# A change to a kernel

A Trainium2 kernel in raw Bass. Each change is traced through the code before it is run; then its result is given, and at the end why.

## The inputs

From the reference program:

~~~python
D_MODEL = 1024
BATCH = 1
SEQ = 512
DEPTH = 2
DEC_BATCH = 1
DEC_SEQ = 64
PAST_LEN = 1024
CHUNK = 64
HEAD_DIM = 64
A_HEADS = 4
A_WIDTH = A_HEADS * HEAD_DIM
A_BAND_CHUNKS = 8
A_WINDOW = A_BAND_CHUNKS * CHUNK
REL_MAX = 128
REL_SIZE = REL_MAX + CHUNK
B_HEADS = 8
B_WIDTH = B_HEADS * HEAD_DIM
Q_BLOCK = 128
C_GROUPS = 4
C_GROUP_W = 64
C_WIDTH = C_GROUPS * C_GROUP_W
C_CHUNK = 128
N_BRANCH = 3
P_TOTAL = 3 * A_WIDTH + 3 * B_WIDTH + B_HEADS + 2 * C_WIDTH + N_BRANCH * D_MODEL
D_FF = 2752
FFN_RES = 0.5
N_MOD = 9
RMS_EPS = 1e-6
NEG_INF = -1e30
FORGET_BIAS_INIT = 3.0
kernel_name = "hybrid_streaming_encoder_step"
_drawn_inputs = setup_inputs
def setup_inputs(seed: int = 0) -> dict:
    key = jax.random.key(seed)
    ks = jax.random.split(key, 26)
    def nrm(k, shape, s=1.0):
        return jax.random.normal(k, shape, jnp.float32) * s
    a_rows = min(A_WINDOW, PAST_LEN)
    return {
        "x_prompt": nrm(ks[0], (BATCH, SEQ, D_MODEL)),
        "x_sample": nrm(ks[1], (DEC_BATCH, DEC_SEQ, D_MODEL)),
        "c_prompt": nrm(ks[2], (BATCH, D_MODEL)),
        "c_sample": nrm(ks[3], (DEC_BATCH, D_MODEL)),
        "cache_a_k": nrm(ks[4], (DEPTH, DEC_BATCH, a_rows, A_HEADS, HEAD_DIM)),
        "cache_a_v": nrm(ks[5], (DEPTH, DEC_BATCH, a_rows, A_HEADS, HEAD_DIM)),
        "cache_b_k": nrm(ks[6], (DEPTH, DEC_BATCH, PAST_LEN, B_HEADS, HEAD_DIM)),
        "cache_b_v": nrm(ks[7], (DEPTH, DEC_BATCH, PAST_LEN, B_HEADS, HEAD_DIM)),
        "cache_b_logf": jax.nn.log_sigmoid(FORGET_BIAS_INIT + nrm(ks[8], (DEPTH, DEC_BATCH, PAST_LEN, B_HEADS))),
        "w_ada": nrm(ks[9], (DEPTH, D_MODEL, N_MOD * D_MODEL), 0.5 * D_MODEL ** -0.5),
        "b_ada": nrm(ks[10], (DEPTH, N_MOD * D_MODEL), 0.02),
        "norm_g": 1.0 + nrm(ks[11], (DEPTH, 6, D_MODEL), 0.01),
        "ffn_w1": nrm(ks[12], (DEPTH, 2, D_MODEL, 2 * D_FF), D_MODEL ** -0.5),
        "ffn_w2": nrm(ks[13], (DEPTH, 2, D_FF, D_MODEL), D_FF ** -0.5),
        "w_in": nrm(ks[14], (DEPTH, D_MODEL, P_TOTAL), D_MODEL ** -0.5),
        "b_forget": FORGET_BIAS_INIT + nrm(ks[15], (DEPTH, B_HEADS), 0.1),
        "b_gate": nrm(ks[16], (DEPTH, N_BRANCH * D_MODEL), 0.02),
        "a_rel_bias": nrm(ks[17], (DEPTH, A_HEADS, REL_SIZE), 0.5),
        "c_vnorm_g": 1.0 + nrm(ks[18], (DEPTH, C_WIDTH), 0.01),
        "c_spatial_w": nrm(ks[19], (DEPTH, C_GROUPS, C_CHUNK, C_CHUNK), C_CHUNK ** -0.5),
        "c_spatial_b": 1.0 + nrm(ks[20], (DEPTH, C_GROUPS, C_CHUNK), 0.1),
        "w_br_a": nrm(ks[21], (DEPTH, A_WIDTH, D_MODEL), A_WIDTH ** -0.5),
        "w_br_b": nrm(ks[22], (DEPTH, B_WIDTH, D_MODEL), B_WIDTH ** -0.5),
        "w_br_c": nrm(ks[23], (DEPTH, C_WIDTH, D_MODEL), C_WIDTH ** -0.5),
        "w_out": nrm(ks[24], (DEPTH, D_MODEL, D_MODEL), D_MODEL ** -0.5),
    }
def setup_inputs(seed=0):
    import zlib
    import numpy as np
    out = dict(_drawn_inputs(seed))
    spreads = {}
    factors = {'cache_b_logf': 46.388,
     'norm_g': 5.156,
     'b_gate': 8.0,
     'a_rel_bias': 3.011,
     'c_vnorm_g': 22.884,
     'cache_b_v': 3.444,
     'b_forget': 4.128}
    for name, (base, spread) in spreads.items():
        noise = np.random.default_rng([zlib.crc32(name.encode()), seed]).standard_normal(out[name].shape)
        drawn = base * np.exp(spread * noise) if base else spread * noise
        out[name] = jnp.asarray(drawn.astype(out[name].dtype))
    for name, factor in factors.items():
        out[name] = (out[name] * factor).astype(out[name].dtype)
    return out
~~~

## The kernel

This version passes the check below. Parts that the changes do not touch are left out, as marked.

~~~python
import itertools
import numpy as np
import concourse.bass as bass
from concourse import mybir
F32 = mybir.dt.float32
F32R = mybir.dt.float32r
ACT = mybir.ActivationFunctionType
ALU = mybir.AluOpType
AXX = mybir.AxisListType.X
P = 128
D_MODEL = 1024
SEQ = 512
DEC = 64
TOK = SEQ + DEC
HALF = TOK // 2
DEPTH = 2
PAST = 1024
A_WIN = 512
HD = 64
# ... lines 20 to 24 left out
KD = D_MODEL // P
KF = -(-D_FF // P)
N_MOD = 9
# ... lines 28 to 35 left out
TWINS = UNITS // 2
# ... lines 37 to 49 left out
ALIGN = 128
GAP = 512
TRI = 3 * KD
CHUNK_TILES = KD
CHUNK_COLS = CHUNK_TILES * P
# ... lines 55 to 61 stand in the diff
assert 2 * TAIL == P
CHUNKS = [("f1a", F1_CHUNKS), ("f2a", KF), ("tri", 3 * (NP + 1)), ("uc", 2), ("gate", 4 * KD), ("out", KD),
          ("f1b", F1_CHUNKS), ("f2b", KF)]
NORMED = 5
F1_GROUPS = KF - 2 - JOINS
TRI_PAIRS = [0, 1, 2] + [(g + T + 1) % 2 for T in range(1, NP + 1) for g in range(3)]
GROUPS = [("f1a", F1_GROUPS, F1_GROUPS), ("f2a", KD // 2, KD // 2), ("tri", TRI_PAIRS.count(0), TRI_PAIRS.count(1)), ("uc", 1, 1),
          ("gate", 3 * KD, 3 * KD), ("out", 4, 3), ("f1b", F1_GROUPS, F1_GROUPS), ("f2b", KD // 2, KD // 2)]
N_MODS = DEPTH * N_MOD
FIRST_MODS = (1, 0)
# ... lines 72 to 80 stand in the diff
    half, units, at = 0, [], {}
    for stage, first, second in ADA_STAGES:
        at[stage] = len(units)
        for part, mods in ((0, first), (1, second)) if first else ():
            half ^= part
            units += [(stage, half, m * KD + t) for m in mods for t in range(KD)]
    at[None] = len(units)
    return units, at
# ... lines 89 to 113 stand in the diff
    return {1: (1, 1), 2: (1, 2), 3: (1, 2), 5: (1, 1), 6: (1, 2), 7: (1, 2)}.get(m, (0, 0))
def running(counts):
    at, base = [0] * (len(counts[0]) - 1), {}
    for name, *n in counts:
        base[name] = tuple(at)
        at = [x + y for x, y in zip(at, n)]
# ... lines 120 to 123 left out
def chunk(l, ph, i):
    return l * CHUNK_N + CHUNK_AT[ph][0] + i
def raw_loads(c):
    i = c % CHUNK_N
    for at in (chunk(0, "f1a", f1_chunk(JOIN0)), chunk(0, "f1b", f1_chunk(JOIN0))):
        if at <= i < at + 4 * JOINS:
            return (1, 1, 2, int(i - at < 4 * JOINS - 4))[(i - at) % 4]
    return 1
def raw_landed(c):
    return 16 * sum(raw_loads(k) for k in range(c % SLOTS, c + 1, SLOTS))
def join_bank(i, j):
    return (7 * (i - JOIN0) + j + 4) % 8
def joined_index(ab, i):
    return (ab == "b") * JOINS + i - JOIN0
def chunk_cols(c):
    return GATE_COLS if c % CHUNK_N == chunk(0, "tri", GATE_AT) else CHUNK_COLS
def f2_tiles(o):
# ... lines 141 to 149 left out
BANDS_AT = 2
# ... lines 151 to 162 left out
H_GROUPS = ((0, 1), (1, 2), (2, 4), (4, 6), (6, 8))
# ... lines 164 to 188 left out
def is_last(l, j):
    return l == DEPTH - 1 and j == 2
# ... lines 191 to 194 left out
        self.sem = nc.alloc_semaphore(name)
        self.per_layer, self.slots, self.step = per_layer, slots, step
    def done(self, l, n):
        return (l * self.per_layer + n + 1) * self.step + self.slots
# ... lines 199 to 213 left out
    for at in (17, 21, 14, 5, 3, 2, 22, 18, 10, 7, 6):
# ... lines 215 to 219 left out
    done, end = STAGE_ENDS[st - 1] if st else LEAD, st * TRI + (part + 1) * KD
    for step, n in enumerate(stage_work(st)):
# ... lines 222 to 250 left out
def build_program(nc, ins, outs):
    arena = [(nc.sbuf_base + 31) // 32 * 32]
    def sb(name, shape, dt=F32, at=None):
        n = int(np.prod(shape[1:])) * 4
        if at is None and n >= ALIGN * SLOTS:
            arena[0] = (arena[0] + ALIGN - 1) // ALIGN * ALIGN
        if at is None:
            at = arena[0]
            arena[0] += (n + 31) // 32 * 32
# ... lines 260 to 265 stand in the diff
    w_lo = sb("w_lo", [P, SLOTS, CHUNK_COLS], F32R)
    w_in = sb("w_raw", [P, SLOTS, CHUNK_COLS], at=w_at)
# ... lines 268 to 273 stand in the diff
    const = sb("const", [P, NCONST, P])
    x_at = arena[0]
# ... lines 276 to 278 left out
    arena[0] = xl_at + KD * XW * 4
# ... lines 280 to 295 left out
    big = arena[0] + (ALIGN - arena[0]) % (2 * ALIGN)
    hid_hi = sb("hid_hi", [P, KF, TOK], F32R, at=big)
    hid_lo = sb("hid_lo", [P, KF - 1, TOK], F32R, at=big + KF * TOK * 4)
    sil = sb("sil", [P, KF, TOK], at=big)
# ... lines 300 to 309 stand in the diff
    start_bands = sb("start_bands", [P, TOK], at=big + 5 * TOK * 4)
    first_at = big + 7 * TOK * 4
    ada_first = sb("ada_first", [P, 4, KD, ADA_K], at=first_at)
# ... lines 313 to 327 left out
    at = [att]
# ... lines 329 to 362 left out
    ps = nc.alloc_psum_tensor("ps", [P, 8, 512], F32)
    pair = [ps[:, 2 * p:2 * p + 2, 0:HALF] for p in range(4)]
    sum_y = [ps[:, bank, 0:HALF] for bank in (4, 7)]
    def shifted(p):
        return ps[:, 2 * p + 1, HALF:HALF + SH]
    ada_out = [ps[:, bank, 0:ADA_K] for bank in (5, 6)]
    start_ps = ps[:, 5:7, 0:HALF]
    first_ps = [ps[:, 7, i * P:(i + 1) * P] for i in range(4)]
    first_turn = [ps[:, 1, i * P:(i + 1) * P] for i in range(4)]
    score = [ps[:, 4, :], ps[:, 5, :]]
    turned = ps[:, 6, :]
    f_sum = ps[:, 4, P:2 * P]
    def sample_score(e):
        return score[e] if e < 2 else turned
# ... lines 377 to 382 stand in the diff
    f_sample = nc.dram_tensor("f_sample", (DEPTH, B_HEADS, DEC), F32, kind="Internal").ap()
    def two(ap):
# ... lines 385 to 387 left out
    S = lambda *a, **k: Signal(nc, *a, **k)
    raw_full = [S(f"raw_full{s}", 0, step=16) for s in range(SLOTS)]
    hi_ready = S("hi_ready", 0)
    lo_ready = S("lo_ready", 0)
    chunk_done = S("chunk_done", 0)
# ... lines 393 to 399 stand in the diff
    c_rows_out = S("c_rows_out", 0, step=16)
    c_half_in = S("c_half_in", 0, step=16)
# ... lines 402 to 412 left out
    part_taken = S("part_taken", 2 * JOINS)
    joined = S("joined", 2 * JOINS * 7)
    sil_half = S("sil_half", 2 * JOINS)
    hid_joined = S("hid_joined", 2 * JOINS)
    t_sum = S("t_sum", 2 * 4)
    t_high = S("t_high", 2 * 4)
# ... lines 419 to 443 left out
    h_ready = S("h_ready", 6 * len(H_GROUPS))
# ... lines 445 to 510 left out
    def h_index(j, b, k):
        return (j * 2 + b) * len(H_GROUPS) + next(i for i, (k0, k1) in enumerate(H_GROUPS) if k0 <= k < k1)
    def shifts(l, n):
        at = (l * N_MOD + 3 * n) * KD
        return ada_all[:, at:at + KD, :]
    def following(l, j):
        return (l, j + 1) if j < 2 else (l + 1, 0)
# ... lines 518 to 523 left out
    def _(sp):
# ... lines 525 to 534 left out
        def row_of(name, index):
            return ins[name][index:index + 1, :, :].rearrange("a p n -> (a p) n")
        def mixer_inputs(l):
            sp.wait_ge(ada_used.sem, ada_used.done(0, ADA_ENDS[l, "f2a"] - 1))
# ... lines 539 to 548 left out
        def load(l, ph, i, src, index):
            c = chunk(l, ph, i)
            if c >= SLOTS:
                sp.wait_ge(chunk_done.sem, chunk_done.done(0, c - SLOTS))
# ... lines 553 to 555 left out
        def load_joined(l, ab, i):
# ... lines 557 to 564 left out
            for v, parts in enumerate(loads):
                slot = (c + v) % SLOTS
                sp.wait_ge(chunk_done.sem, chunk_done.done(0, c + v - SLOTS))
                spare_read(l, ab, c + v)
                if parts is None:
                    sp.dma_start(w_in[:, slot, :].rearrange("p (a n) -> p a n", a=2),
                                 ins["f1"][at:at + 2, :, 0:n].rearrange("a p n -> p a n")
                                 ).then_inc(raw_full[slot].sem, 16)
                else:
                    for to, src in parts:
                        sp.dma_start(w_in[:, slot, to:to + n], src).then_inc(raw_full[slot].sem, 16)
        def spare_read(l, ab, c):
            i, v = divmod(c - SLOTS - chunk(l, "f1" + ab, f1_chunk(JOIN0)) - 3, 4)
            if v == 0 and 0 <= i < JOINS - 1:
                sp.wait_ge(w_sum.sem, w_sum.done(l, 4 * (joined_index(ab, JOIN0) + i + 1) + 2))
        def load_f1(l, ab, i):
# ... lines 581 to 584 left out
                return
            else:
                halves = (0, 1)
# ... lines 588 to 593 stand in the diff
            sp.dma_start(tail_ug[TAIL:P, :], tail_gu[0:TAIL, :]).then_inc(tail_in.sem, 16)
        first_ada(*FIRST_PARTS[0])
        for l in range(DEPTH):
# ... lines 597 to 605 left out
            for name, out in (("cache_a_k", "roll_k"), ("cache_a_v", "roll_v")):
                sp.dma_start(outs[out][l:l + 1, :, :], ins[name][l:l + 1, DEC:A_WIN, :]).then_inc(roll_out.sem, 16)
            for i in range(KF):
# ... lines 609 to 614 stand in the diff
                    mixer_inputs(l)
            for i in (0, 1):
                load(l, "uc", i, ins["uc"], l * 2 + i)
# ... lines 618 to 621 left out
            for i in range(KF):
                load_f1(l, "b", i)
            for i in range(KF):
# ... lines 625 to 630 stand in the diff
                sp.dma_start(outs["h"][:, k0:k1, columns(b)], h[:, k0:k1, columns(b)]).then_inc(out_h.sem, 16)
    @block.tensor
    def _(pe):
        credits(pe, [prob_turned, o_summed])
        mm, turn_in = nc.tensor.matmul, nc.tensor.transpose
        def split_tile(out, c, t, hi, lo, cols, first, last, halves=BOTH):
# ... lines 637 to 655 left out
        def whole_chunk(l, ph, i, p, group, hi, lo, cols, gate=None):
# ... lines 657 to 663 left out
            r.then_inc(chunk_done.sem, 1)
        def chunk_pair(l, ph, i, pairs, cols, ab):
# ... lines 666 to 668 left out
            for k in range(KD):
                for s in (0, 1):
                    r = split_tile(pairs[s], c + s, k, x_hi[:, k, :], x_lo[:, k, :], cols, k == 0, k == KD - 1)
                    if k == KD - 1:
                        r.then_inc(chunk_done.sem, 1)
                if k < KD - 1:
                    r.then_inc(x_read.sem, 1)
        def joined_pair(l, ab, i):
            ph, n = "f1" + ab, joined_index(ab, i)
            c = chunk(l, ph, f1_chunk(i))
            def part(j, v, half, hi, lo):
                slot, bank = (c + v) % SLOTS, join_bank(i, j)
                for k in range(half_k):
                    at = (half * half_k + k) * P
                    wh, wl = w_hi[:, slot, at:at + P], w_lo[:, slot, at:at + P]
                    for m, (w, moved) in enumerate(((wh, hi(k)), (wh, lo(k)), (wl, hi(k)))):
                        r = mm(ps[:, bank, 0:HALF], w, moved, start=k == 0 and m == 0,
                               stop=k == half_k - 1 and m == 2)
                return r
# ... lines 688 to 694 stand in the diff
            if i == JOIN0:
                pe.wait_ge(hid_ready.sem, hid_ready.done(l, (ab == "b") * (NORMED + 1) + NORMED - 1))
            else:
                pe.wait_ge(joined.sem, joined.done(l, 7 * (n - 1) + 4))
# ... lines 699 to 701 left out
            part(1, 0, 1, *t_block(2)).then_inc(chunk_done.sem, 1)
# ... lines 703 to 706 left out
            part(3, 1, 1, *t_block(3)).then_inc(chunk_done.sem, 1)
# ... lines 708 to 712 left out
            part(5, 2, 1, *x_block(half_k, 0)).then_inc(chunk_done.sem, 1)
            chunk_ready(c + 3)
            if i == JOIN0:
                pair_free(l, ph, 1, f1_group(1, JOIN1))
            else:
                pe.wait_ge(joined.sem, joined.done(l, 7 * (n - 1) + 5))
            part(6, 3, 0, *x_block(half_k, 1)).then_inc(chunk_done.sem, 1)
        def x_half(l, ph, s, k, b):
            return split_tile(s, chunk(l, ph, s), k, x_hi[:, k, :], x_lo[:, k, :], moving, k == 0, k == KD - 1, (b,))
        def sum_of_y(l, j, b):
            pe.wait_ge(y_added.sem, y_added.done(l, last_piece(j, b)))
# ... lines 724 to 744 left out
        def x_tiles(l, ph, n, b, group, ks):
            for k in ks:
                pe.wait_ge(x_ready.sem, x_ready.done(l, x_index(n, b, k)))
                for s in group:
                    r = x_half(l, ph, s, k, b)
                    if b and k == KD - 1:
                        r.then_inc(chunk_done.sem, 1)
# ... lines 752 to 801 left out
        def first_ada(i):
            m, half = FIRST_PARTS[i]
# ... lines 804 to 813 left out
        def ffn(l, ab, n):
# ... lines 815 to 819 left out
            whole_chunk(l, ph, 3, 1, 1, x_hi, x_lo, moving,
                        gate=(lambda t: t == BANDS_AT and sum_of_h(*((l, n - 1) if n else (l - 1, 2))))
# ... lines 822 to 830 left out
            for i in range(NORMED, KF):
                if JOIN0 <= i < JOIN1:
                    joined_pair(l, ab, i)
                    continue
                if i == JOIN1:
                    pe.wait_ge(joined.sem, joined.done(l, 7 * joined_index(ab, JOIN1 - 1) + 5))
                whole_chunk(l, ph, f1_chunk(i), 0, f1_group(0, i), x_hi, x_lo, split_columns,
                            gate=x_is_full if i == NORMED else None)
                if i < KF - 1:
                    whole_chunk(l, ph, f1_chunk(i) + 1, 1, f1_group(1, i), x_hi, x_lo, split_columns)
            ph = "f2" + ab
            at = 0 if ab == "a" else KF + KD
            for o in range(KD - 1):
                p, group = y_pair(n, o)
                pair_free(l, ph, p, group)
                for t in f2_tiles(o):
# ... lines 847 to 856 left out
                    if t % CHUNK_TILES == CHUNK_TILES - 1:
                        r.then_inc(chunk_done.sem, 1)
# ... lines 859 to 863 left out
            for b in BOTH:
                for t in f2_tiles(o):
# ... lines 866 to 877 left out
                    if b and t % CHUNK_TILES == CHUNK_TILES - 1:
                        r.then_inc(chunk_done.sem, 1)
            if is_last(l, n):
                last_sum_of_y(l, n)
        def out_products(l):
            for i in range(KD - 3):
                whole_chunk(l, "out", i, *y_pair(1, i), m_hi, m_lo, split_columns,
                            gate=(lambda t: pe.wait_ge(prod_lo.sem, prod_lo.done(l, KF + t))) if i == 0 else None)
# ... lines 886 to 948 left out
        def before_pairs(l):
# ... lines 950 to 981 left out
            for T in (0, 1):
                for n, hh in itertools.product(range(4), (0, 1)):
                    g, rows = 2 * T + hh, slice(HD * hh, HD * hh + HD)
                    mm(ps[rows, 5 + T, n * P:(n + 1) * P], v_tok_c[:, n, g * HD:(g + 1) * HD], w_mix[:, g, :],
                       start=True, stop=True)
                for hh in (0, 1):
                    g, rows = 2 * T + hh, slice(HD * hh, HD * hh + HD)
# ... lines 989 to 992 left out
        def stage(l, st, cached, seg0, work):
            base = st * UNITS
            def scores(pair_no, e=0):
                _, i, m, _, _, segs = unit_shape(2 * pair_no, cached)
# ... lines 997 to 1005 left out
                for hh in (0, 1):
                    rows = slice(hh * HD, hh * HD + HD)
# ... lines 1008 to 1015 left out
            def turn(u):
                hh, i, m, nk, nb, _ = unit_shape(u, cached)
# ... lines 1018 to 1037 left out
            def weigh(pair_no):
                n, u = st * TWINS + pair_no, 2 * pair_no
                _, i, m, nk, nb, _ = unit_shape(u, cached)
# ... lines 1041 to 1045 left out
                for b in range(nb):
                    w = min(P, nk - b * P)
                    for hh in (0, 1):
                        cols = slice(hh * HD, hh * HD + HD)
# ... lines 1050 to 1111 left out
        def merge(l):
            for m in range(KD):
# ... lines 1114 to 1124 left out
                for t0, t1, p, group in ((0, 2, 1, 1), (2, 6, 0, 2), (6, 8, 1, 2)):
# ... lines 1126 to 1128 left out
                    r.then_inc(branch_done.sem if t1 < KD else chunk_done.sem, 1)
# ... lines 1130 to 1147 left out
    def _(act):
        credits(act, [prob_t_ready, acc_free[0]])
        A, copy = nc.scalar.activation, nc.scalar.copy
        begun = [0]
        def split_hi():
# ... lines 1153 to 1161 left out
            copy(w_hi[:, c % SLOTS, :], w_in[:, c % SLOTS, :]).then_inc(hi_ready.sem, 1)
        def high_of_joined(l, ab, i, v):
            c = begun[0]
            assert c == chunk(l, "f1" + ab, f1_chunk(i) + v)
            begun[0] += 1
            act.wait_ge(w_sum.sem, w_sum.done(l, 4 * joined_index(ab, i) + (0, 1, 3, 2)[v]))
            n = CHUNK_COLS if v < 3 else CHUNK_COLS // 2
# ... lines 1169 to 1175 stand in the diff
        def joined_parts(l, ab, i):
            ph, n = "f1" + ab, joined_index(ab, i)
            act.wait_ge(half_done.sem, half_done.done(l, 3 * n))
            copy(sil[:, i, columns(0)], ps[:, join_bank(i, 0), 0:HALF]).then_inc(part_taken.sem, 1)
            if i > JOIN0:
                high_of_joined(l, ab, i, 2)
            if i == JOIN0:
                act.wait_ge(acc_free[1].sem, acc_free[1].done(l, GROUP_AT[ph][1] + f1_group(1, i - 1)))
                copy(hid_hi[:, i - 1, :], hid[:, i - 1, :]).then_inc(prod_hi.sem, 1)
# ... lines 1185 to 1192 left out
            act.wait_ge(joined.sem, joined.done(l, 7 * n + 6))
# ... lines 1194 to 1196 left out
        def chunk_over(l, ph, i):
            act.wait_ge(chunk_done.sem, chunk_done.done(0, chunk(l, ph, i)))
        def ffn_up(l, ab):
            ph, at = "f1" + ab, (0 if ab == "a" else KF + KD)
            mine, first = (0, 0) if ab == "a" else (NORMED + 1, 3)
# ... lines 1202 to 1211 left out
            for i in range(NORMED):
                if i == 1 and not l and ab == "a":
                    split_hi()
                if i < 2:
                    act.wait_ge(g_scaled.sem, g_scaled.done(l, first + i))
                elif i < NORMED - 1:
                    act.wait_ge(acc_free[0].sem, acc_free[0].done(l, GROUP_AT[ph][0] + f1_group(0, i)))
                else:
# ... lines 1220 to 1223 left out
                    act.wait_ge(g_scaled.sem, g_scaled.done(l, first + 2))
# ... lines 1225 to 1227 left out
                act.wait_ge(hid_ready.sem, hid_ready.done(l, mine + i))
                copy(hid_hi[:, i, :], hid[:, i, :]).then_inc(prod_hi.sem, 1)
# ... lines 1230 to 1234 left out
                elif i == 2:
                    split_hi()
                    for k in range(KD // 2, KD):
# ... lines 1238 to 1243 stand in the diff
                if JOIN0 <= i < JOIN1:
                    joined_parts(l, ab, i)
# ... lines 1246 to 1255 left out
                act.wait_ge(chunk_done.sem, chunk_done.done(0, chunk(l, ph, f1_chunk(i))))
# ... lines 1257 to 1263 left out
                copy(hid_hi[:, i, :], hid[:, i, :]).then_inc(prod_hi.sem, 1)
# ... lines 1265 to 1268 left out
            act.wait_ge(hid_ready.sem, hid_ready.done(l, mine + NORMED))
            copy(hid_hi[:, KF - 1, :], tail_hid[:, :]).then_inc(prod_hi.sem, 1)
# ... lines 1271 to 1369 left out
        def ffn_down(l, ab, j):
# ... lines 1371 to 1380 left out
            def half(b, o):
# ... lines 1382 to 1389 left out
        def out_down(l):
# ... lines 1391 to 1393 left out
            def half(b, i):
# ... lines 1395 to 1464 left out
        def stage(l, st, cached, seg0, o_tile, last):
# ... lines 1466 to 1470 left out
            def expo(u):
                hh, i, m, nk, nb, _ = unit_shape(u, cached)
# ... lines 1473 to 1476 left out
            def take_turned(u):
                hh, i, m, nk, nb, _ = unit_shape(u, cached)
# ... lines 1479 to 1499 left out
            def take_o(pair_no):
                _, i, m, _, _, _ = unit_shape(2 * pair_no, cached)
# ... lines 1502 to 1551 left out
        for half in (0, 1):
# ... lines 1553 to 1581 left out
    def _(dve):
        credits(dve, [acc_free[1], y_added, scores_taken, o_taken])
        V = nc.vector
        begun = [0]
        def split_lo():
# ... lines 1587 to 1600 left out
            V.tensor_tensor(w_lo[:, s, :], w_in[:, s, :], w_hi[:, s, :], ALU.subtract).then_inc(lo_ready.sem, 1)
        def low_of_joined(l, ab, i, v):
# ... lines 1603 to 1606 left out
            dve.wait_ge(w_sum.sem, w_sum.done(l, 4 * joined_index(ab, i) + (1, 3, 3, 3)[v]))
            dve.wait_ge(hi_ready.sem, hi_ready.done(0, c))
            V.tensor_tensor(w_lo[:, s, 0:n], w_in[:, s, 0:n], w_hi[:, s, 0:n], ALU.subtract).then_inc(lo_ready.sem, 1)
        def low_of_t(l, ab, order):
# ... lines 1611 to 1617 stand in the diff
            c = chunk(l, ph, f1_chunk(i))
            s1, u2 = sil[:, i, columns(0)], sil[:, i, columns(1)]
            c21, u3 = hid[:, i, columns(0)], hid[:, i, columns(1)]
            if part == 0:
                dve.wait_ge(part_taken.sem, part_taken.done(l, n))
                dve.wait_ge(half_done.sem, half_done.done(l, 3 * n + 1))
                out, base, j = u2, s1, 2
            elif part == 1:
                dve.wait_ge(chunk_done.sem, chunk_done.done(0, c))
                dve.wait_ge(joined.sem, joined.done(l, 7 * n))
                out, base, j = u3, u2, 1
            elif part == 2:
                dve.wait_ge(chunk_done.sem, chunk_done.done(0, c + 1))
                dve.wait_ge(joined.sem, joined.done(l, 7 * n + 1))
# ... lines 1632 to 1635 left out
            elif part == 4:
                dve.wait_ge(joined.sem, joined.done(l, 7 * n + 2))
                out, base, j = u3, u3, 4
            elif part == 5:
                dve.wait_ge(chunk_done.sem, chunk_done.done(0, c + 2))
                out, base, j = s1, s1, 5
            else:
                dve.wait_ge(chunk_done.sem, chunk_done.done(0, c + 3))
                dve.wait_ge(joined.sem, joined.done(l, 7 * n + 3))
                out, base, j = u2, u2, 6
            V.tensor_tensor(out, base, ps[:, join_bank(i, j), 0:HALF], ALU.add if part else ALU.subtract
                            ).then_inc(joined.sem, 1)
        def product_of_joined(l, ab, i):
            n = joined_index(ab, i)
            dve.wait_ge(sil_half.sem, sil_half.done(l, n))
            dve.wait_ge(joined.sem, joined.done(l, 7 * n + 4))
            V.scalar_tensor_tensor(out=hid[:, i, :], in0=hid[:, i, :], scalar=-1.0, in1=sil[:, i, :],
                                   op0=ALU.mult, op1=ALU.mult).then_inc(hid_joined.sem, 1)
        def low_of_hid(l, ab, i):
            dve.wait_ge(prod_hi.sem, prod_hi.done(l, (0 if ab == "a" else KF + KD) + i))
            V.tensor_tensor(hid_lo[:, i, :], hid[:, i, :], hid_hi[:, i, :], ALU.subtract).then_inc(prod_lo.sem, 1)
# ... lines 1657 to 1683 left out
        def ada(l, ph, n):
            for u in range(modulated[0], min(modulated[0] + n, ADA_ENDS[l, ph])):
# ... lines 1686 to 1696 stand in the diff
        def modulated_all(l, ph):
            assert modulated[0] == ADA_ENDS[l, ph], (l, ph, modulated[0])
        def ffn_up(l, ab):
            ph, at = "f1" + ab, (0 if ab == "a" else KF + KD)
            mine, first = (0, 0) if ab == "a" else (NORMED + 1, 3)
            if l or ab == "b":
                norm_of_h(*((l, 1) if ab == "b" else (l - 1, 2)))
            for i in range(NORMED):
                if i == 0:
# ... lines 1706 to 1712 left out
                    dve.wait_ge(chunk_done.sem, chunk_done.done(0, chunk(l, ph, 3)))
# ... lines 1714 to 1717 left out
                elif i < NORMED - 1:
                    if i == 3:
                        dve.wait_ge(chunk_done.sem, chunk_done.done(0, chunk(l, ph, 6)))
# ... lines 1721 to 1724 left out
                    dve.wait_ge(chunk_done.sem, chunk_done.done(0, chunk(l, ph, 2 * i + 1)))
# ... lines 1726 to 1728 left out
                else:
# ... lines 1730 to 1733 left out
                    dve.wait_ge(chunk_done.sem, chunk_done.done(0, chunk(l, ph, 2 * i + 1)))
# ... lines 1735 to 1737 left out
                dve.wait_ge(sil_ready.sem, sil_ready.done(l, mine + i))
# ... lines 1739 to 1743 left out
                if i == 1:
                    dve.wait_ge(chunk_done.sem, chunk_done.done(0, chunk(l, ph, 4)))
# ... lines 1746 to 1752 left out
            for i in range(NORMED, KF - 1):
# ... lines 1754 to 1756 left out
                if i == NORMED:
# ... lines 1758 to 1761 left out
                    low_of_t(l, ab, 3)
                    low_of_joined(l, ab, JOIN0, 1)
# ... lines 1764 to 1770 stand in the diff
                if i == JOIN0 - 1:
                    low_of_joined(l, ab, JOIN0, 3)
                else:
# ... lines 1774 to 1780 stand in the diff
            dve.drain()
            dve.sem_inc(tail_made.sem, 1)
            split_lo()
            modulated_all(l, ph)
            dve.wait_ge(sil_ready.sem, sil_ready.done(l, mine + NORMED))
# ... lines 1786 to 1788 left out
            V.tensor_tensor(upper, tail_hid[TAIL:P, :], upper, ALU.subtract).then_inc(prod_lo.sem, 1)
# ... lines 1790 to 1812 left out
        def low_shift(l, n, index):
            dve.wait_ge(shift_high.sem, index)
# ... lines 1815 to 1826 stand in the diff
            if not is_last(l, j):
                low_shift(*following(l, j), shift_high.done(l, j))
# ... lines 1829 to 1835 left out
        def norm_of_y(l, j, b, step):
            cols, n = columns(b), (2 * j + b) * 3 + step
# ... lines 1838 to 1855 left out
        def scale_z(l, j, b, i):
            k0, k1 = H_GROUPS[i]
            r1 = rms[:, R1:R1 + 1, columns(b)].to_broadcast((P, k1 - k0, HALF))
            if i == 0:
                dve.wait_ge(y_norm_step.sem, y_norm_step.done(l, (2 * j + b) * 3 + 2))
# ... lines 1861 to 1866 stand in the diff
        def x_low(l, n, b, k):
            dve.wait_ge(x_high.sem, x_high.done(l, x_index(n, b, k)))
            for _, g, part in spans((b,)):
# ... lines 1870 to 1981 left out
        def ada_add(i):
            m, half = FIRST_PARTS[i]
            dve.wait_ge(ada_turned.sem, ada_turned.done(0, i))
            k0 = m * KD + half * KD // 2
            mine = ada_all[:, k0:k0 + KD // 2, :]
# ... lines 1987 to 1998 left out
        def fold_pre(l, n):
            for g in (0, 1):
                V.scalar_tensor_tensor(out=pre_scale[:, n, :, g], in0=modulation(l, 3 * n + 1, g), scalar=1.0,
                                       in1=norm_g[:, l, 2 * n, :], op0=ALU.add, op1=ALU.mult)
            dve.drain()
# ... lines 2004 to 2153 left out
        def stage(l, st, cached, seg0, o_tile, last):
# ... lines 2155 to 2214 left out
            def take_o(pair_no):
                _, i, m, _, _, _ = unit_shape(2 * pair_no, cached)
                n, cols = st * TWINS + pair_no, slice(i * P, i * P + m)
# ... lines 2218 to 2268 left out
                    dve.wait_ge(chunk_done.sem, chunk_done.done(0, chunk(l, "gate", 4 * m + br)))
# ... lines 2270 to 2286 left out
                dve.wait_ge(chunk_done.sem, chunk_done.done(0, chunk(l, "gate", 4 * m + 3)))
# ... lines 2288 to 2351 left out
    def _(pool):
        pool.sem_inc(kv_free.sem, kv_free.slots)
        def dma(dst, src, signal):
            nc.gpsimd.dma_start(dst, src).then_inc(signal.sem, 16)
        def row_of(name, index):
            return ins[name][index:index + 1, :, :].rearrange("a p n -> (a p) n")
# ... lines 2358 to 2363 left out
        def sum_of_w(l, ab, i, order):
# ... lines 2365 to 2374 left out
            elif order == 2:
                pool.wait_ge(w_sum.sem, w_sum.done(l, at + 1))
                pool.wait_ge(chunk_done.sem, chunk_done.done(0, c + 3 - SLOTS))
# ... lines 2378 to 2384 left out
        def t_sums(l, ab):
            n = (ab == "b") * 4
            pool.wait_ge(x_full_made.sem, x_full_made.done(l, (ab == "b") * KD + KD - 1))
            x00, x01 = x_full[:, 0:half_k, columns(0)], x_full[:, 0:half_k, columns(1)]
# ... lines 2389 to 2399 stand in the diff
            t_sums(l, ab)
            for i in range(JOIN0, JOIN1):
# ... lines 2402 to 2404 left out
        def ada_loads(l, ph, begin=0, end=None):
            first, last = ADA_AT[l, ph], ADA_ENDS[l, ph]
            for u in range(first + begin, last if end is None else first + end):
                _, half, n = ADA_UNITS[u]
                cols = slice(half * ADA_K, (half + 1) * ADA_K)
                if c_changes(u):
# ... lines 2411 to 2419 stand in the diff
            dma(cache_v[:, 0:n // P, :].rearrange("p t n -> p (t n)"), row_of("cv_" + ab, index), cv_in)
        def strip_rows(l, a):
            dma(strip[:, :, :].rearrange("p a n -> p (a n)"), row_of("strip", l * A_PAIRS + a), strip_in)
# ... lines 2423 to 2425 left out
        def sample_decay_rows(l, b):
            for hh in (0, 1):
                rows, g = slice(hh * HD, hh * HD + HD), b * 2 + hh
# ... lines 2429 to 2446 left out
        def stage(l, st, k_tile, v_tile, after):
# ... lines 2448 to 2497 left out
def tiles(w, k_tiles, chunks):
    n, rows, cols = w.shape
# ... lines 2500 to 2502 left out
def layout(v):
# ... lines 2504 to 2511 left out
    ada = f["w_ada"].reshape(DEPTH, KD, P, N_MOD, D_MODEL).transpose(0, 3, 1, 2, 4)
    first = ada.reshape(N_MODS * KD, P, D_MODEL)[0:RING_FROM].reshape(2, KD, P, 2, ADA_K)
# ... lines 2514 to 2521 left out
    g["f1"] = tiles(w1, KD, 1)
# ... lines 2523 to 2534 left out
    for first, heads in ((3 * A_HEADS * HD, B_HEADS), (0, A_HEADS)):
# ... lines 2536 to 2545 left out
    g["gate"] = tiles(np.concatenate([gl, br], 2).transpose(0, 1, 3, 2, 4).reshape(DEPTH, D_MODEL, -1), KD, 1)
# ... lines 2547 to 2563 left out
    for ab, heads, n in (("a", A_HEADS, A_WIN), ("b", B_HEADS, PAST)):
# ... lines 2565 to 2571 left out
def kernel(**inputs):
# ... lines 2573 to 2576 left out
    ins = {k: nc.dram_tensor(f"in_{k}", a.shape, mybir.dt.from_np(a.dtype), kind="ExternalInput").ap()
# ... lines 2578 to 2588 left out
    def sample(t, heads, before=None):
# ... lines 2590 to 2599 left out
~~~

## The check

Each version is built for the chip and then run in the instruction-level simulator with its race detector on. The run must end, and the outputs must be finite and agree with the reference within bounds. A version can fail by a data race, a semaphore race, a deadlock, NaN or inf, wrong values, a read of memory that it has not written, or a refusal by the build. The simulator fills memory that was never written with NaN and refuses most reads of bytes that still belong to an earlier tile. The race detector takes semaphore waits and drains, with what follows from them, as order. Queue order serves between TensorE's matmuls and transposes, except in the row-tile case below; on another engine it does not order a compute instruction's write after an earlier compute instruction's read, whatever the distance. It also counts as data races, when nothing orders them, two engines on one PSUM bank and 32-partition quadrant, reads included; two matmuls from different row tiles of one tiling mode into one bank and quadrant; and two Pool instructions in which different Q7 cores both read or both write the same 16 partitions, the cores being counted from each operand's start partition. A wait on an engine's compute instruction covers its earlier compute instructions. Most reads of SBUF or PSUM bytes last written under another tensor's name are refused, padding included.

## Change 1, to the kernel above

~~~diff
--- before.py
+++ after.py
@@ -55,7 +55,7 @@
 GATE_AT, GATE_COLS = 3, KD * P // 4
 SLOTS = 5
 F1_LOADS = 2 * KF - 1
-JOIN0, JOIN1 = 6, 13
+JOIN0, JOIN1 = 6, 17
 JOINS = JOIN1 - JOIN0
 F1_CHUNKS = F1_LOADS + 2 * JOINS
 TAIL = D_FF - (KF - 1) * P
@@ -72,9 +72,9 @@
 RING_FROM = 2 * KD
 FIRST_PARTS = [(m, half) for m in FIRST_MODS for half in (0, 1)]
 ADA_K = D_MODEL // 2
-ADA_STAGES = [((0, "f1a"), (2, 4), (2, 4)), ((0, "f2a"), (3, 5, 7), (3, 5)), ((0, "gate"), (6, 7), (6,)),
-              ((0, "f1b"), (8, 10), (8, 10)), ((0, "f2b"), (9, 11), (9, 11)), ((1, "f1a"), (12, 13), (12, 13)),
-              ((1, "f2a"), (14, 16), (14, 16)), ((1, "gate"), (15,), (15,)), ((1, "f1b"), (17,), (17,)),
+ADA_STAGES = [((0, "f1a"), (2,), (2,)), ((0, "f2a"), (4, 3, 5, 7), (4, 3, 5)), ((0, "gate"), (7, 6), (6,)),
+              ((0, "f1b"), (8,), (8,)), ((0, "f2b"), (9, 10, 12, 13), (9, 10, 12)), ((1, "f1a"), (11,), (11,)),
+              ((1, "f2a"), (14, 15), (13, 14, 15)), ((1, "gate"), (16,), (16,)), ((1, "f1b"), (17,), (17,)),
               ((1, "f2b"), (), ())]
 AFTER_PAIRS = ((0, "gate"), (1, "gate"))
 def ada_units():
@@ -89,25 +89,30 @@
 ADA_UNITS, ADA_AT = ada_units()
 ADA_ENDS = {stage: min(a for a in ADA_AT.values() if a > ADA_AT[stage]) if mods else ADA_AT[stage]
             for stage, mods, _ in ADA_STAGES}
+def ada_slots(u):
+    return 2 if ADA_UNITS[u][0][1] == "gate" else 4
+ADA_SLOT = [(u - ADA_AT[stage]) % ada_slots(u) for u, (stage, _, _) in enumerate(ADA_UNITS)]
+ADA_TURN = [ADA_SLOT[:u].count(slot) for u, slot in enumerate(ADA_SLOT)]
+def ada_before(u):
+    return max((v for v in range(u) if ADA_SLOT[v] == ADA_SLOT[u]), default=None)
 def c_loads(u):
     return sum(c_changes(v) for v in range(u + 1))
 def c_changes(u):
     stage, half, _ = ADA_UNITS[u]
     return u == 0 or half != ADA_UNITS[u - 1][1] or (u == ADA_AT[stage] and stage in AFTER_PAIRS)
 SHIFT_AT = {0: 6, 1: 1, 2: 6}
-def f1_units(l, ab, i):
-    if (l, ab) == (1, "b"):
-        return 2 if i >= JOIN1 else 0
-    return {13: 5, 14: 5, 15: 6, 17: 4, 18: 4, 19: 4, 20: 4}.get(i, 0)
+def f1_units(i):
+    return {17: 5, 18: 3, 19: 4, 20: 4}.get(i, 0)
 def f1_group(p, i):
     return i - 2 + p - (JOINS if i >= JOIN1 else 0) if i >= NORMED else max(0, i - 1) if p == 0 else i
 def f1_chunk(i):
     return 2 * i + 2 * min(max(0, i - JOIN0), JOINS)
 def f2_units(l, ab):
-    if (l, ab) == (0, "a"):
-        return iter([2, 3] * 4 + [2, 2, 0] + [2] * 8 + [0] * KF)
-    half = {(0, "a"): 8, (0, "b"): 8, (1, "a"): 8, (1, "b"): 0}[l, ab]
-    return iter([2] * half + [0] + [2] * half + [0] * KF)
+    if (l, ab) == (1, "b"):
+        return iter([0] * KF)
+    if l:
+        return iter([2] * 8 + [0] + [3, 2, 3, 2, 3, 2, 3, 3, 3] + [0] * KF)
+    return iter([3, 3, 3, 4, 3, 3, 3, 3, 4, 3] + [0] + [3] * 8 + [0] * KF)
 def gate_units(l, m):
     if l == 0:
         return {1: (2, 2), 2: (2, 2), 3: (2, 2), 4: (2, 2), 6: (2, 2), 7: (2, 2)}.get(m, (0, 0))
@@ -260,6 +265,7 @@
         assert at + n <= nc.sbuf_usable_end, (name, at + n, nc.sbuf_usable_end)
         return nc.alloc_sbuf_tensor_at(name, shape, dt, offset=at)
     h = sb("h", [P, KD, TOK])
+    h_at = arena[0] - KD * TOK * 4
     w_hi = sb("w_hi", [P, SLOTS, CHUNK_COLS], F32R)
     w_at = arena[0]
     w_gate = sb("w_gate", [P, SLOTS, CHUNK_COLS], at=w_at - SLOTS * CHUNK_COLS * 4)
@@ -268,6 +274,8 @@
     ada_at = arena[0]
     c_half = sb("c_half", [P, 2, ADA_K])
     ada_w = sb("ada_w", [P, 2, ADA_K])
+    ada_slot = [ada_w[:, s, :] for s in (0, 1)] + \
+        [sb(f"ada_more{k}", [P, ADA_K], at=h_at + k * TOK * 4)[:, :] for k in (KD - 2, KD - 1)]
     mask = sb("mask", [P, NMASK, P], at=ada_at)
     c_bias = sb("c_bias", [P, 2, P], at=ada_at + NMASK * P * 4)
     fx = sb("fx", [P, 6, NT, B_HEADS], at=ada_at + (NMASK + 2) * P * 4)
@@ -300,10 +308,10 @@
     hid = sb("hid", [P, KF - 1, TOK], at=big + KF * TOK * 4)
     x_full = sb("x_full", [P, KD, TOK], at=big + 6 * TOK * 4)
     half_k = KD // 2
-    t_hi = sb("t_hi", [P, 4, half_k, HALF], F32R, at=big + 14 * TOK * 4)
-    t_at = big + (KF + JOIN1) * TOK * 4
-    t_raw = sb("t_raw", [P, 4, half_k, HALF], at=t_at)
-    t_lo = sb("t_lo", [P, 4, half_k, HALF], F32R, at=t_at)
+    t_hi = sb("t_hi", [P, 4, half_k, HALF], F32R, at=h_at)
+    t_at = [big + (rows + JOIN1) * TOK * 4 + n * half_k * HALF * 4 for rows in (KF, 0) for n in (0, 1)]
+    t_raw = [sb(f"t_raw{t}", [P, half_k, HALF], at=t_at[t]) for t in range(4)]
+    t_lo = [sb(f"t_lo{t}", [P, half_k, HALF], F32R, at=t_at[t]) for t in range(4)]
     rms = sb("rms", [P, 3, TOK], at=big + 2 * TOK * 4)
     sq_h = sb("sq_h", [P, KD, TOK], at=big + 5 * TOK * 4)
     sq_in = sb("sq_in", [P, KD, XW], at=xl_at)
@@ -377,6 +385,7 @@
     att_out = ps[:, 7, 0:P]
     turned_more = ps[0:DEC, 7, 256:256 + P]
     v_more = ps[0:DEC, 7, 384:384 + P]
+    h_scratch = nc.dram_tensor("h_scratch", (P, KD, TOK), F32, kind="Internal").ap()
     c_scratch = nc.dram_tensor("c_scratch", (2, D_MODEL), F32, kind="Internal").ap()
     f_prompt = nc.dram_tensor("f_prompt", (DEPTH, B_HEADS, SEQ), F32, kind="Internal").ap()
     f_cached = nc.dram_tensor("f_cached", (DEPTH, B_HEADS, PAST), F32, kind="Internal").ap()
@@ -393,7 +402,9 @@
     acc_free = [S(f"acc_free{s}", GROUP_N[s], 1) for s in (0, 1)]
     first_full = [S(f"first_full{s}", 0, step=16) for s in range(4)]
     first_used = S("first_used", 0)
-    ada_full = [S(f"ada_full{s}", 0, step=16) for s in (0, 1)]
+    ada_full = [S(f"ada_full{s}", 0, step=16) for s in range(4)]
+    h_spilled = S("h_spilled", 8, step=16)
+    h_back = S("h_back", 8, step=16)
     ada_used = S("ada_used", 0)
     c_rows_in = S("c_rows_in", 0, step=16)
     c_rows_made = S("c_rows_made", 0)
@@ -588,6 +599,26 @@
             for u in halves:
                 spare_read(l, ab, chunk(l, "f1" + ab, f1_chunk(i) + u))
                 load(l, "f1" + ab, f1_chunk(i) + u, ins["f1"], (2 * l + (ab == "b")) * F1_LOADS + 2 * i + u)
+            if i in (3, 4) and (l or ab == "b"):
+                for k in range(4 * (i - 3), 4 * (i - 2), 2):
+                    spill_h(l, ab, k)
+            elif i == JOIN1 + 2:
+                sp.wait_ge(chunk_done.sem, chunk_done.done(0, chunk(l, "f1" + ab, f1_chunk(JOIN1) - 1)))
+                for k in range(0, KD - 2, 2):
+                    reload_h(l, ab, k)
+        def spill_h(l, ab, k):
+            before = (l, 1) if ab == "b" else (l - 1, 2)
+            sp.wait_ge(h_ready.sem, h_ready.done(before[0], h_index(before[1], 1, k + 1)))
+            sp.dma_start(h_scratch[:, k:k + 2, :], h[:, k:k + 2, :]).then_inc(h_spilled.sem, 16)
+        def reload_h(l, ab, k):
+            if l or ab == "b":
+                sp.wait_ge(h_spilled.sem, h_spilled.done(l, (ab == "b") * 4 - 1))
+                sp.dma_start(h[:, k:k + 2, :], h_scratch[:, k:k + 2, :]).then_inc(h_back.sem, 16)
+            else:
+                sp.dma_start(h[:, k:k + 2, :], ins["x"][:, k:k + 2, :]).then_inc(h_back.sem, 16)
+        def last_of_h(l, ab):
+            sp.wait_ge(ada_used.sem, ada_used.done(0, ADA_ENDS[l, "f2" + ab] - 1))
+            reload_h(l, ab, KD - 2)
         def exchange_tail(l, f):
             sp.wait_ge(tail_made.sem, tail_made.done(l, f))
             sp.dma_start(tail_ug[0:TAIL, :], tail_gu[TAIL:P, :]).then_inc(tail_in.sem, 16)
@@ -609,6 +640,7 @@
                 load(l, "f2a", i, ins["f2"], l * 2 * KF + i)
                 if i == TAIL_AT:
                     exchange_tail(l, 0)
+            last_of_h(l, "a")
             for i in range(3 * (NP + 1)):
                 load(l, "tri", i, ins["tri"], l * 3 * (NP + 1) + i)
                 if i == MIX_AT:
@@ -625,6 +657,7 @@
                 load(l, "f2b", i, ins["f2"], l * 2 * KF + KF + i)
                 if i == TAIL_AT:
                     exchange_tail(l, 1)
+            last_of_h(l, "b")
         for b in BOTH:
             for k0, k1 in OUT_H:
                 sp.wait_ge(h_ready.sem, h_ready.done(DEPTH - 1, h_index(2, b, k1 - 1)))
@@ -688,7 +721,7 @@
             def x_block(k0, b):
                 return (lambda k: x_hi[:, k0 + k, split_columns(b)]), (lambda k: x_lo[:, k0 + k, split_columns(b)])
             def t_block(t):
-                return (lambda k: t_hi[:, t, k, :]), (lambda k: t_lo[:, t, k, :])
+                return (lambda k: t_hi[:, t, k, :]), (lambda k: t_lo[t][:, k, :])
             def t_wait(order):
                 if i == JOIN0:
                     pe.wait_ge(t_ready.sem, t_ready.done(l, (ab == "b") * 4 + order))
@@ -1169,7 +1202,7 @@
             copy(w_hi[:, c % SLOTS, 0:n], w_in[:, c % SLOTS, 0:n]).then_inc(hi_ready.sem, 1)
         def high_of_t(l, ab, t, order):
             act.wait_ge(t_sum.sem, t_sum.done(l, (ab == "b") * 4 + (0, 2, 1, 3)[t]))
-            copy(t_hi[:, t, :, :], t_raw[:, t, :, :]).then_inc(t_high.sem, 1)
+            copy(t_hi[:, t, :, :], t_raw[t][:, :, :]).then_inc(t_high.sem, 1)
         def high_of_hid(l, ab, i):
             act.wait_ge(hid_joined.sem, hid_joined.done(l, joined_index(ab, i)))
             copy(hid_hi[:, i, :], hid[:, i, :]).then_inc(prod_hi.sem, 1)
@@ -1238,6 +1271,8 @@
                         full_of_h(l, ab, k)
                 elif i == 3:
                     split_hi()
+                    if l or ab == "b":
+                        act.wait_ge(h_spilled.sem, h_spilled.done(l, (ab == "b") * 4 - 1))
                     high_of_t(l, ab, 2, 0)
                     high_of_t(l, ab, 1, 1)
             for i in range(NORMED, KF - 1):
@@ -1611,7 +1646,7 @@
             n, t = (ab == "b") * 4, (2, 1, 3, 0)[order]
             dve.wait_ge(t_sum.sem, t_sum.done(l, n + 3))
             dve.wait_ge(t_high.sem, t_high.done(l, n + order))
-            V.tensor_tensor(t_lo[:, t, :, :], t_raw[:, t, :, :], t_hi[:, t, :, :], ALU.subtract
+            V.tensor_tensor(t_lo[t][:, :, :], t_raw[t][:, :, :], t_hi[:, t, :, :], ALU.subtract
                             ).then_inc(t_ready.sem, 1)
         def join_parts(l, ab, i, part):
             ph, n = "f1" + ab, joined_index(ab, i)
@@ -1686,11 +1721,12 @@
                 at = ADA_UNITS[u][2]
                 if c_changes(u):
                     dve.wait_ge(c_half_in.sem, c_half_in.done(0, c_loads(u) - 1))
-                dve.wait_ge(ada_full[u % 2].sem, ada_full[u % 2].done(0, u // 2))
+                mine = ada_slot[ADA_SLOT[u]]
+                dve.wait_ge(ada_full[ADA_SLOT[u]].sem, ada_full[ADA_SLOT[u]].done(0, ADA_TURN[u]))
                 for g in (0, 1):
                     so_far = ada_all[:, at, g:g + 1]
-                    out = ada_w[:, u % 2, :] if g else ada_out[u % 2]
-                    r = V.tensor_tensor_reduce(out, ada_w[:, u % 2, :], c_half[:, g, :], 1.0, so_far,
+                    out = mine if g else ada_out[u % 2]
+                    r = V.tensor_tensor_reduce(out, mine, c_half[:, g, :], 1.0, so_far,
                                                ALU.mult, ALU.add, so_far)
                 r.then_inc(ada_used.sem, 1)
                 modulated[0] += 1
@@ -1764,7 +1800,7 @@
                     low_of_joined(l, ab, JOIN0, 2)
                 else:
                     split_lo()
-                    ada(l, ph, f1_units(l, ab, i) // 2)
+                    ada(l, ph, f1_units(i) // 2)
                 dve.wait_ge(chunk_done.sem, chunk_done.done(0, chunk(l, ph, f1_chunk(i) + 1)))
                 dve.wait_ge(acc_free[0].sem, acc_free[0].done(l, GROUP_AT[ph][0] + f1_group(0, i)))
                 V.tensor_tensor(two(hid[:, i, :]), pair[1], two(sil[:, i, :]), ALU.mult).then_inc(acc_free[1].sem, 1)
@@ -1774,7 +1810,7 @@
                     split_lo()
                 low_of_hid(l, ab, i)
                 if i >= JOIN1:
-                    ada(l, ph, f1_units(l, ab, i) - f1_units(l, ab, i) // 2)
+                    ada(l, ph, f1_units(i) - f1_units(i) // 2)
             i = KF - 1
             dve.wait_ge(chunk_done.sem, chunk_done.done(0, chunk(l, ph, f1_chunk(i))))
             V.tensor_copy(two(tail_gu[:, :]), pair[0]).then_inc(acc_free[0].sem, 1)
@@ -1815,12 +1851,11 @@
             V.tensor_tensor(x_lo[:, :, SHIFT_COLS], shifts(l, n), x_hi[:, :, SHIFT_COLS], ALU.subtract)
         def full_tiles(l, j, begin):
             fold_post(l, j)
-            if not is_last(l, j):
-                fold_pre(*following(l, j))
             dve.sem_inc(post_ready.sem, 1)
             for p in pieces(j):
                 begin(p)
                 if p == SHIFT_AT[j] and not is_last(l, j):
+                    fold_pre(*following(l, j))
                     dve.drain()
                     dve.sem_inc(shift_made.sem, 1)
                 add_y(l, j, p)
@@ -1861,6 +1896,8 @@
             V.tensor_tensor(z[:, k0:k1, split_columns(b)], z[:, k0:k1, split_columns(b)], r1, ALU.mult).then_inc(z_scaled.sem, 1)
         def new_h(l, j, b, i):
             k0, k1 = H_GROUPS[i]
+            if j != 1:
+                dve.wait_ge(h_back.sem, h_back.done(l, (j == 2) * 4 + 3))
             dve.wait_ge(z_scaled.sem, z_scaled.done(l, h_index(j, b, k0)))
             V.tensor_tensor(h[:, k0:k1, columns(b)], h[:, k0:k1, columns(b)], z[:, k0:k1, split_columns(b)], ALU.add
                             ).then_inc(h_ready.sem, 1)
@@ -2389,11 +2426,11 @@
             x10, x11 = x_full[:, half_k:KD, columns(0)], x_full[:, half_k:KD, columns(1)]
             if (l, ab) == (0, "a"):
                 pool.wait_ge(c_rows_out.sem, c_rows_out.done(0, 0))
-            nc.gpsimd.tensor_tensor(t_raw[:, 0, :, :], x00, x01, ALU.subtract).then_inc(t_sum.sem, 1)
-            nc.gpsimd.tensor_tensor(t_raw[:, 2, :, :], x11, x01, ALU.subtract).then_inc(t_sum.sem, 1)
+            nc.gpsimd.tensor_tensor(t_raw[0][:, :, :], x00, x01, ALU.subtract).then_inc(t_sum.sem, 1)
+            nc.gpsimd.tensor_tensor(t_raw[2][:, :, :], x11, x01, ALU.subtract).then_inc(t_sum.sem, 1)
             for t, before, x, op, order in ((1, 0, x11, ALU.add, 0), (3, 1, x10, ALU.subtract, 2)):
                 pool.wait_ge(t_sum.sem, t_sum.done(l, n + order))
-                nc.gpsimd.tensor_tensor(t_raw[:, t, :, :], t_raw[:, before, :, :], x, op).then_inc(t_sum.sem, 1)
+                nc.gpsimd.tensor_tensor(t_raw[t][:, :, :], t_raw[before][:, :, :], x, op).then_inc(t_sum.sem, 1)
         def sums_and_loads(l, ab):
             ph = "f1" + ab
             ada_loads(l, ph, 0, 2)
@@ -2411,9 +2448,11 @@
                     if u:
                         pool.wait_ge(ada_used.sem, ada_used.done(0, u - 1))
                     dma(c_half[:, :, :], c_scratch[:, cols].partition_broadcast(P), c_half_in)
-                if u > 1:
-                    pool.wait_ge(ada_used.sem, ada_used.done(0, u - 2))
-                dma(ada_w[:, u % 2, :], row_of("ada", n - RING_FROM)[:, cols], ada_full[u % 2])
+                if ada_before(u) is not None:
+                    pool.wait_ge(ada_used.sem, ada_used.done(0, ada_before(u)))
+                if ph in ("f1a", "f1b") and u - first in (2, 3):
+                    pool.wait_ge(chunk_done.sem, chunk_done.done(0, chunk(l, ph, f1_chunk(JOIN1) - 1)))
+                dma(ada_slot[ADA_SLOT[u]], row_of("ada", n - RING_FROM)[:, cols], ada_full[ADA_SLOT[u]])
         def caches(l, ab, index):
             n = PAST if ab == "b" else A_WIN
             dma(cache_k[:, 0:n], row_of("ck_" + ab, index), ck_in)
~~~

### Trace

1. The hunks in order.
   - `JOIN1` 13 to 17, so `JOINS` goes from 7 to 11.
   - `ADA_STAGES` is reordered.
   - `ada_slots`, `ADA_SLOT`, `ADA_TURN` and `ada_before` are new; `f1_units` and `f2_units` are new tables.
   - `h_at` is kept. `ada_slot` gains two slots over rows 6 and 7 of `h`.
   - `t_hi` moves onto `h`. `t_raw` and `t_lo` become four tiles in rows 17–20 of `hid` and `hid_hi`.
   - `h_scratch` (DRAM) is added, with `h_spilled`, `h_back` and four `ada_full`.
   - SP gets spills, reloads and `last_of_h`.
   - PE, ACT, DVE and Pool follow the new tile names; ACT waits on `h_spilled`.
   - `fold_pre` moves to the shift piece, `new_h` waits on `h_back`, and Pool's loads wait by slot.

2. Geometry. `KF` = 22, and one `TOK` row is 2304 bytes. `t_hi` is 4·4·288·4 = 18432 bytes, exactly `h` (8·2304). Each `t_raw` is 4608 bytes, two rows: tiles 0 and 1 take `hid` rows 17–20, tiles 2 and 3 take `hid_hi` rows 17–20. Those rows are used as `hid`/`sil` from i = 17 on, after the last joined chunk. No overrun, since `hid` has 21 rows.

3. Do the modulation counts close? An f1 stage has 8 + 8 units, and `{17: 5, 18: 3, 19: 4, 20: 4}` gives 16, with the half change after 8. Layer 0 f2 has 32 + 24; the list gives 32, 0, 24. Layer 1 f2a has 16 + 24; the list gives 16, 0, 24. The gate stages need 24 and 16, and the tables give 24 and 16. Mod 13 is done in half 0 in (0,"f2b") and half 1 in (1,"f2a"). Mod 7 likewise takes half 1 in f2a, half 0 in gate. Counts agree.

4. Is `fold_pre` late enough? After f2a it needs mod 4, after f2b mod 10, in both halves, with shifts 3 and 9. That is 48 of 56 units, the 17th call, before piece 6. The call sites are left out. f2 has 22 chunks and piece 6 ends near tile 154, in chunk 19, so a call per chunk would suffice. No fault shown.

5. Semaphore values. Spills: four for (0,b), (1,a) and (1,b). `h_spilled.done` gives 64 at (0, 3), (8−1+1)·16 = 128 at (1, −1), and 192 at (1, 3). The totals match. `h_back` gets 3 + 1 per FFN; `done(l, 3)` and `done(l, 7)` are full totals. The Trainium skill says only the full multiple of 16 means the data landed, and these waits ask for every DMA issued so far.

6. Can `t_hi` overwrite `h` too early? `high_of_t` waits for `t_sum`, which follows `x_full_made`, and in later FFNs for `h_spilled`. ACT has also waited for `hid_ready` of the first rows, which DVE raises after its split. SP's `spill_h` waits for `h_ready` of half 1. Rows 0–5 are reloaded after chunk `f1_chunk(JOIN1) - 1` = 55 is done, when PE has read all of `t_hi`. Closed.

7. Slots 2 and 3 lie on `t_hi[3]`. The load for `u - first in (2, 3)` waits for the same chunk 55; the reload of rows 6 and 7 waits for `ADA_ENDS[l, "f2" + ab] - 1`. Each slot has its own `ada_full`, and `ada_before` holds its next load. Whether `new_h` could stand ahead of the last `ada` call is in left-out lines.

8. SP at i = 19 loads chunks 60 and 61, which need chunks 55 and 56 done, so the added wait for 55 cannot stall it.

9. PSUM banks under the new `JOINS`. `join_bank` is `(7 * (i - JOIN0) + j + 4) % 8`. Old last pair, i = 12: base 46, so j = 0..6 take banks 6, 7, 0, 1, 2, 3, 4. New last pair, i = 16: base 74, so they take 2, 3, 4, 5, 6, 7, 0. The sum j = 6 now sits in bank 0.

10. What follows on PE? After part 6 of i = 16 comes i = 17: `pe.wait_ge(joined.sem, joined.done(l, 7 * joined_index(ab, JOIN1 - 1) + 5))`, then `whole_chunk(l, ph, f1_chunk(i), 0, ...)` into `pair[0]`, banks 0 and 1. DVE raises `joined` once per part; parts 5 and 6 are the last two, since `product_of_joined` takes index 4 and ACT takes index 6. Index 5 thus covers sum j = 5, not j = 6. In the old layout j = 6 was in bank 4, which neither pair uses, so index 5 was enough. Now DVE's last part, `V.tensor_tensor(out, base, ps[:, join_bank(i, j), 0:HALF], ...)` with j = 6, reads bank 0 while PE may write it.

11. Does another wait cover it? `pair_free` for group `17 - 2 - 11` = 4 asks for the release of group 3, from i = 5, far earlier. DVE's part 6 waits for chunk 55, so it runs after PE's part 6 and beside PE's next work. The low split of chunk 56 is the one remaining edge: if DVE made it after part 6, `lo_ready` would order the read. That place is left out. Chunk 56 goes to slot 1, freed by chunk 51, so it can be split during i = 16. The explicit wait for index 5 would be redundant if that split came even after part 5, which points to an earlier split. The page on PSUM says a TensorE write and a VectorE read of one bank and quadrant collide even at disjoint columns.

12. The ada outputs in banks 5 and 6 meet j = 3 and j = 4 of i = 16, which DVE's own waits for PE's sums and for `joined` index 4 in `product_of_joined` cover. This does not add a fault.

13. Weighing. Spills, slots and counts close. The bank rotation for 11 joins puts the last sum in bank 0, and the unchanged wait stops one increment short of its reader. The left-out split order could close it, but the printed wait argues otherwise. The forecast is a data race between PE's first chunk after the joined pairs and DVE's last joined sum.

Verdict before the run: it fails with a data race (chance of passing: 33 in 100).

### Result

The version failed with a data race.

~~~text
PsumBankConflict: PSUM bank conflict (core 0): DVE READ(ps) and the earlier PE WRITE(ps) both use PSUM bank 0, partitions 0-31, and nothing orders them: the earlier instruction is PE instruction #1653 and engine DVE is only synchronized with PE instructions through #1650.
Prior Instruction I-3064 :  PE Matmult out=[dt.float32@ps_set:[[4096, 128], [1, 288]]] in=[dt.float32r@x_lo_63_set:[[5120, 128], [1, 288]], dt.float32r@w_hi_50_set+1024:[[5120, 128], [1, 128]]] start_tensor_calc=False stop_tensor_calc=False tile_size=(128, 128) tile_position=(0, 0) 
Current Instruction I-26202 : DVE TensorTensor wait:S[joined]>=74 out=[dt.float32@sil_76_set+9504:[[12672, 128], [1, 288]]] in=[dt.float32@sil_76_set+9504:[[12672, 128], [1, 288]], dt.float32@ps_set:[[4096, 128], [1, 288]]] op=AluOpType.add  update:S[joined]++1
~~~

## Trying a fix

Step 10 found it. PE #1653 is chunk 56's matmul (`w_hi` slot 1) into bank 0; the DVE add, waiting for `joined` at 74, is part 6 of i = 16. PE waits for 76; the repair must wait for that part's own increment, 77.

~~~diff
--- before.py
+++ after.py
@@ -867,5 +867,5 @@
                     continue
                 if i == JOIN1:
-                    pe.wait_ge(joined.sem, joined.done(l, 7 * joined_index(ab, JOIN1 - 1) + 5))
+                    pe.wait_ge(joined.sem, joined.done(l, 7 * joined_index(ab, JOIN1 - 1) + 6))
                 whole_chunk(l, ph, f1_chunk(i), 0, f1_group(0, i), x_hi, x_lo, split_columns,
                             gate=x_is_full if i == NORMED else None)
~~~

Index 6 counts all seven sums of i = 16, so PE enters bank 0 only after DVE's last read of it. Part 6 needs only chunk 55 and earlier sums, which PE has already issued, so a deadlock is unlikely unless left-out DVE code asks for chunk 56 first. The other banks' sums come earlier and stay covered. The larger risk is a second fault in the spills, the shared slots or the left-out modulation calls, hidden until now; a pass is still likelier. Chance of passing: 70 in 100.

The patched version failed with a data race.

~~~text
RaceCondition: Single-core race (core 0)
WRITE(ps) without proper synchronization with prior op WRITE(ps) which is DVE instruction #268, but this WRITE is only synchronized with DVE instructions through #265.
Prior Instruction I-26229 : DVE TENSOR_TENSOR_REDUCE wait:S[ada_full2]>=16 out=[dt.float32@ps_set+2560:[[4096, 128], [1, 512]], dt.float32@ada_all_71_set+36:[[288, 128], [1, 1]]] in=[dt.float32@ada_more6_56_set:[[512, 128], [1, 512]], dt.float32@c_half_54_set:[[1024, 128], [1, 512]], dt.float32@ada_all_71_set+36:[[288, 128], [1, 1]], 1] isa_opcode=174 verify=True op_name=TENSOR_TENSOR_REDUCE rd1_en=True subdim=0 shape=CustomDveShape.TTSS imm2=0.0 row=1 perf_max=0 stateful=False 
[cut]
~~~

### A second try, on top of the first

The bank 0 conflict is no longer reported; another fault, hidden behind it, now shows. Offset 2560 is bank 5, `ada_out[0]`. `ada_all` at 36 is tile 18, group 0, hence u = 2, which waits on `ada_full2`. The second instruction's entry is cut; likely it is u = 4, the next unit to write `ada_out[u % 2]` there. With two slots, the load of u waited for `ada_used` of u - 2, so `ada_full` also ordered DVE's scratch writes. The new Pool wait on `ada_before(u)` makes slot 0's load wait only for u = 0, while the scratch still alternates between two banks. DVE must wait for unit u - 2 itself. That keeps the four load slots; delaying Pool's loads would give up the deeper prefetch, and no printed line names two spare banks.

~~~diff
--- before.py
+++ after.py
@@ -1723,4 +1723,6 @@
                     dve.wait_ge(c_half_in.sem, c_half_in.done(0, c_loads(u) - 1))
                 mine = ada_slot[ADA_SLOT[u]]
+                if u > 1:
+                    dve.wait_ge(ada_used.sem, ada_used.done(0, u - 2))
                 dve.wait_ge(ada_full[ADA_SLOT[u]].sem, ada_full[ADA_SLOT[u]].done(0, ADA_TURN[u]))
                 for g in (0, 1):
~~~

The count for u - 2 follows that unit's second instruction, so it covers the first, which wrote the same scratch bank. DVE has already issued both, so the wait cannot deadlock on its own queue. It restores in every stage with four slots the order that two slots gave. What remains is a third fault behind this one, in the reloads of `h`, the overlay of `t_hi` or the moved `fold_pre`; those looked ordered in the printed lines, so a pass is likelier. Chance of passing: 69 in 100.

The patched version passed the check.

The pass bears out both orders together: PE's wait for the seventh sum and DVE's wait for unit u - 2. It was not run on a chip. The second wait orders the scratch writes and keeps the four load slots; it gives up only starting a unit before unit u - 2 has finished. That the other writer was u = 4 stays an inference.

## Why change 1 failed

The first deciding rule is the PSUM page's: two engines may not use one bank and quadrant unordered. With `JOIN1` = 13 the last j = 6 lay in bank 4, outside both pairs. On a chip a colliding read mostly gets wrong data with status 1004, and a write landing first replaces the sum.

The second fault, as inferred above, is on DVE alone. The check does not take its queue as order between two writes of one scratch bank. No printed line reads `ada_out`, so in the printed code the order of those two writes decides no result; the second wait meets the check's rule.

The trace in hindsight. Step 9 decided the first fault (base 74, so j = 6 in bank 0), with step 10, where index 5 stops one increment short of the reader. Step 11 left open whether the low split of chunk 56 orders the read and guessed from the redundancy of a wait; the message settles it: the write #1653 came before the read, and DVE was synchronized with PE only through #1650, so neither order held.

The trace missed the second fault. Step 7 followed the data in the slots, and step 12 compared banks 5 and 6 only with the joined sums; neither asked what ordered one unit's scratch write after another's. Step 12 holds for the joined sums that it compares; step 13's "Spills, slots and counts close" went too far. Steps 4, 6 and 7 also rest partly on left-out lines: the `ada` call sites, the `hid_ready` split, and where `new_h` stands. The run of the patched version showed no fault there.

To carry over. When the length of a run that rotates through PSUM banks changes, recompute the last iteration's banks and check that the next user of each bank is ordered after that bank's last use, read or write, on another engine. When a ring of load slots gets deeper, look for scratch that keeps the old depth and was ordered only through the loads.
